# A change to a kernel

A Trainium2 kernel in Tile. Each change is traced through the code before it is run; then its result is given, and at the end why.

## The inputs

From the reference program:

~~~python
D_MODEL = 2048
BATCH = 1
SEQ = 256
DEPTH = 2
DEC_BATCH = 1
DEC_SEQ = 64
PAST_LEN = 256
CHUNK = 64
N_EVEN = (DEPTH + 1) // 2
N_ODD = DEPTH // 2
EPS = 1e-6
SSM_HEAD_DIM = 64
SSM_INNER = D_MODEL
SSM_HEADS = SSM_INNER // SSM_HEAD_DIM
SSM_GROUPS = 4
SSM_STATE = 128
SSM_CONV = 4
SSM_CONV_DIM = SSM_INNER + 2 * SSM_GROUPS * SSM_STATE
ATT_HEAD_DIM = 64
ATT_INNER = D_MODEL
ATT_HEADS = ATT_INNER // ATT_HEAD_DIM
ATT_KV_HEADS = 8
ATT_GROUP = ATT_HEADS // ATT_KV_HEADS
KV_DIM = ATT_KV_HEADS * ATT_HEAD_DIM
WINDOW = 128
CONV_WIDTH = 2 * D_MODEL
SHORT_CONV = 3
EVEN_PROJ = 2 * SSM_INNER + 2 * SSM_GROUPS * SSM_STATE + SSM_HEADS + 2 * ATT_INNER + 2 * KV_DIM
EVEN_MIX = SSM_INNER + ATT_INNER
kernel_name = "hybrid_ssd_swa_shortconv_stream_step"
_drawn_inputs = setup_inputs
def setup_inputs(seed: int = 0) -> dict:
    key = jax.random.key(seed)
    ks = jax.random.split(key, 32)
    def nrm(k, shape, s=1.0):
        return s * jax.random.normal(k, shape, jnp.float32)
    D = D_MODEL
    dt0 = jnp.exp(jax.random.uniform(ks[13], (N_EVEN, SSM_HEADS), jnp.float32, math.log(1e-3), math.log(1e-1)))
    return {
        'x_prompt': nrm(ks[0], (BATCH, SEQ, D)),
        'x_sample': nrm(ks[1], (DEC_BATCH, DEC_SEQ, D)),
        'c_prompt': nrm(ks[2], (BATCH, D)),
        'c_sample': nrm(ks[3], (DEC_BATCH, D)),
        'cache_k': nrm(ks[4], (N_EVEN, DEC_BATCH, WINDOW, ATT_KV_HEADS, ATT_HEAD_DIM)),
        'cache_v': nrm(ks[5], (N_EVEN, DEC_BATCH, WINDOW, ATT_KV_HEADS, ATT_HEAD_DIM)),
        'state_conv_a': nrm(ks[6], (N_EVEN, DEC_BATCH, SSM_CONV - 1, SSM_CONV_DIM)),
        'state_ssm': nrm(ks[7], (N_EVEN, DEC_BATCH, SSM_HEADS, SSM_HEAD_DIM, SSM_STATE), 0.1),
        'state_conv_c': nrm(ks[8], (N_ODD, DEC_BATCH, SHORT_CONV - 1, CONV_WIDTH)),
        'w_ada': nrm(ks[9], (DEPTH, D, 3 * D), D ** -0.5),
        'b_ada': nrm(ks[10], (DEPTH, 3 * D), 0.01),
        'norm_pre': 1.0 + nrm(ks[11], (DEPTH, D), 0.1),
        'norm_post': 1.0 + nrm(ks[12], (DEPTH, D), 0.1),
        'w_in_even': nrm(ks[14], (N_EVEN, D, EVEN_PROJ), D ** -0.5),
        'conv_a_w': nrm(ks[15], (N_EVEN, SSM_CONV, SSM_CONV_DIM), SSM_CONV ** -0.5),
        'conv_a_b': nrm(ks[16], (N_EVEN, SSM_CONV_DIM), 0.1),
        'dt_bias': dt0 + jnp.log(-jnp.expm1(-dt0)),
        'a_log': jnp.log(jax.random.uniform(ks[17], (N_EVEN, SSM_HEADS), jnp.float32, 1.0, 16.0)),
        'd_skip': 1.0 + nrm(ks[18], (N_EVEN, SSM_HEADS), 0.1),
        'norm_ssm': 1.0 + nrm(ks[19], (N_EVEN, SSM_INNER), 0.1),
        'sinks': nrm(ks[20], (N_EVEN, ATT_HEADS)),
        'w_out_even': nrm(ks[21], (N_EVEN, EVEN_MIX, D), EVEN_MIX ** -0.5),
        'w_in_odd': nrm(ks[22], (N_ODD, D, 4 * CONV_WIDTH), D ** -0.5),
        'conv_c_w': nrm(ks[23], (N_ODD, SHORT_CONV, CONV_WIDTH), SHORT_CONV ** -0.5),
        'w_out_odd': nrm(ks[24], (N_ODD, CONV_WIDTH, D), CONV_WIDTH ** -0.5),
    }
def setup_inputs(seed=0):
    import zlib
    import numpy as np
    out = dict(_drawn_inputs(seed))
    spreads = {}
    factors = {'sinks': 8.0}
    for name, (base, spread) in spreads.items():
        noise = np.random.default_rng([zlib.crc32(name.encode()), seed]).standard_normal(out[name].shape)
        drawn = base * np.exp(spread * noise) if base else spread * noise
        out[name] = __import__('jax').numpy.asarray(drawn.astype(out[name].dtype))
    for name, factor in factors.items():
        out[name] = (out[name] * factor).astype(out[name].dtype)
    return out
~~~

## The kernel

This version passes the check below.

~~~python
from contextlib import ExitStack
import concourse.bass as bass
import concourse.tile as tile
from concourse import mybir
from concourse.masks import make_identity
from concourse._compat import with_exitstack
F32 = mybir.dt.float32
F32R = mybir.dt.float32r
I32 = mybir.dt.int32
AF = mybir.ActivationFunctionType
ALU = mybir.AluOpType
AX = mybir.AxisListType
PSUM = bass.MemoryType.PSUM
D = 2048
KT = D // 128
TP, TS = 256, 64
T = TP + TS
NH = 32
NEG = -1.0e30
EPS = 1e-6
LOOK = 2
SPE = 18
AHEAD = 3
RATE_A, RATE_B, RATE_C, RATE_D = 0.55, 0.2, 0.6, 0.14
SEGS = ((0, 0, TP), (1, TP, T))
@with_exitstack
def hybrid_stream_step(ctx: ExitStack, tc: tile.TileContext, i, o):
    nc = tc.nc
    V, S, G, PE = nc.vector, nc.scalar, nc.gpsimd, nc.tensor
    const = ctx.enter_context(tc.tile_pool(name="const", bufs=1))
    wp = ctx.enter_context(tc.tile_pool(name="wp", bufs=3))
    act = ctx.enter_context(tc.tile_pool(name="act", bufs=21))
    psm = ctx.enter_context(tc.tile_pool(name="psm", bufs=3, space=PSUM))
    pss = ctx.enter_context(tc.tile_pool(name="pss", bufs=4, space=PSUM))
    psa = ctx.enter_context(tc.tile_pool(name="psa", bufs=1, space=PSUM))
    dram = ctx.enter_context(tc.tile_pool(name="dram", bufs=1, space=bass.MemoryType.DRAM))
    wk = ctx.enter_context(tc.tile_pool(name="wk", bufs=2))
    ev = ExitStack()
    sp = [ev.enter_context(tc.tile_pool(name="spe", bufs=SPE)), 512]
    def gtile(name, dt=F32):
        return act.tile([128, 4, T], dt, tag="G", name=name)
    def stile(shape, name):
        t = sp[0].tile([128, sp[1]], F32, tag="S", name=name)
        n = 1
        for d in shape[1:]:
            n *= d
        t = t[:, 0:n]
        if len(shape) == 3:
            t = t.rearrange("p (a b) -> p a b", a=shape[1])
        return t[0 : shape[0]]
    def mmps(name):
        return psm.tile([128, T], F32, tag="mm", name=name)
    def sps(shape, name):
        return pss.tile(shape, F32, tag="sm", name=name)
    def load(name, ap, pool=None, eng=None):
        t = (pool or const).tile(list(ap.shape), F32, name=name)
        (eng or nc.sync).dma_start(t, ap)
        return t
    cT = load("cT", i["cT"])
    xin = [gtile(f"x{g}") for g in range(4)]
    for g in range(4):
        nc.sync.dma_start(xin[g], i["xT"][:, 4 * g : 4 * g + 4, :])
    w0 = [act.tile([128, 4, 256], F32, tag="G", name=f"w0_{n}") for n in range(8)]
    for n in range(4):
        nc.sync.dma_start(w0[n], i["wada0"][n])
    early = [wp.tile([128, 16, 128], F32, tag="w", name=f"early{n}") for n in range(2)]
    for n in range(2):
        nc.sync.dma_start(early[n][:, 0:8, :], i["ws1"][0][n])
    for n in range(4, 8):
        nc.sync.dma_start(w0[n], i["wada0"][n])
    bada = load("bada", i["badaT"], eng=G)
    gpre = load("gpre", i["gpreT"], eng=G)
    gpost = load("gpost", i["gpostT"], eng=G)
    V.tensor_scalar(bada[:, :, 1, :], bada[:, :, 1, :], 1.0, None, op0=ALU.add)
    ident = const.tile([128, 128], F32, name="ident")
    make_identity(nc, ident)
    ones = const.tile([128, 128], F32, name="ones")
    V.memset(ones, 1.0)
    tri = const.tile([128, 128], F32, name="tri")
    G.affine_select(tri, ones, pattern=[[1, 128]], base=0, channel_multiplier=-1, compare_op=ALU.is_ge, fill=0.0)
    cs = const.tile([128, KT, 32], F32, name="cs")
    V.memset(cs, 0.0)
    S.activation(cs[:, :, 0:2], cT, AF.Silu)
    es = const.tile([128, 2, 32], F32, name="es")
    V.memset(es, 0.0)
    for s in range(2):
        V.memset(es[:, s, s : s + 1], 1.0)
    jobs, tasks, wait = [], [], [0]
    side = {"gen": None, "rate": 0.0, "due": 0.0}
    def tick():
        if side["gen"]:
            side["due"] += side["rate"]
            while side["due"] >= 1.0:
                side["due"] -= 1.0
                if next(side["gen"], None) is None:
                    side["gen"] = None
                    break
        if tasks:
            wait[0] -= 1
            if wait[0] <= 0:
                step()
    def step():
        w = next(tasks[0], None)
        if w is None:
            tasks.pop(0)
            w = 1
        wait[0] = w
    def run():
        for _ in jobs.pop(0)():
            tick()
    def flush():
        while jobs:
            run()
    def finish_tasks():
        while tasks:
            step()
    def finish_side():
        while side["gen"] and next(side["gen"], None) is not None:
            pass
        side["gen"] = None
    def split(dst_h, dst_l, src):
        S.activation(dst_h, src, AF.Copy)
        V.tensor_tensor(dst_l, src, dst_h.bitcast(F32), op=ALU.subtract)
    def block(src, name, entries, h, pool=wp):
        if early:
            w = early.pop(0)
        else:
            w = pool.tile([128, 16 if pool is wp else 8, 128], F32, tag="w" if pool is wp else "G", name=name)
            nc.sync.dma_start(w[:, 0 : len(entries), :], src)
        for hf in range(len(entries) // 8):
            wh = wp.tile([128, 8, 128], F32R, tag="wh", name=f"{name}h{hf}")
            wl = wp.tile([128, 8, 128], F32R, tag="wl", name=f"{name}l{hf}")
            split(wh, wl, w[:, 8 * hf : 8 * hf + 8, :])
            def mm(wh=wh, wl=wl, part=entries[8 * hf : 8 * hf + 8]):
                for n, (get, kt, st, en, then) in enumerate(part):
                    ps = get()
                    xh, xl = h[0][kt // 4][:, kt % 4, :], h[1][kt // 4][:, kt % 4, :]
                    PE.matmul(ps, lhsT=wh[:, n, :], rhs=xh, start=st, stop=False)
                    PE.matmul(ps, lhsT=wh[:, n, :], rhs=xl, start=False, stop=False)
                    PE.matmul(ps, lhsT=wl[:, n, :], rhs=xh, start=False, stop=en)
                    if then:
                        then(ps)
                    if n % 4 == 3:
                        yield
            jobs.append(mm)
            while len(jobs) > LOOK:
                run()
    def once(name, make=mmps):
        got = []
        def get():
            if not got:
                got.append(make(name))
            return got[0]
        return get
    def unit(src, name, h, then):
        get = once("p" + name)
        block(src, "w" + name, [(get, k, k == 0, k == 15, then if k == 15 else None) for k in range(16)], h)
    def pair(src, name, h, k0, then):
        en = []
        for n in range(2):
            get = once(f"p{name}{n}")
            en += [(get, k0 + k, k == 0, k == 7, then[n] if k == 7 else None) for k in range(8)]
        block(src, "w" + name, en, h)
    mod = [const.tile([128, 3, KT, 2], F32, name=f"mod{l}") for l in range(2)]
    ada_ps = {}
    def ada_pe(l, b, sub, make=None, end=True, raw=None):
        if sub == 0:
            ada_ps[b] = make(f"adap{b}")[:, 0:128] if make else psa.tile([128, 128], F32, tag="ada", name=f"adap{l}_{b}")
        ps = ada_ps[b]
        w = raw
        if raw is None:
            w = wp.tile([128, 4, 512], F32, tag="w", name=f"adaw{l}_{b}_{sub}")
            nc.sync.dma_start(w, i["wada"][l, b, sub])
        for k in range(4):
            kt = 4 * sub + k
            for q in range(4):
                PE.matmul(ps[32 * q : 32 * q + 32, :], lhsT=cs[:, kt, :],
                          rhs=(w[k] if raw else w[:, k, :])[:, 128 * q : 128 * q + 128],
                          start=kt == 0, stop=kt == 15)
        if sub == 3 and end:
            ada_end(l, b, ps)
    def ada_side(blocks):
        kts = [(l, b, kt) for l, b in blocks for kt in range(16)]
        raw = {}
        def fetch(n):
            if n < len(kts):
                l, b, kt = kts[n]
                raw[n] = stile([128, 512], f"adas{l}_{b}_{kt}")
                nc.sync.dma_start(raw[n], i["wada"][l, b, kt // 4, :, kt % 4, :])
        for n in range(AHEAD):
            fetch(n)
        yield 1
        acc = None
        for n, (l, b, kt) in enumerate(kts):
            fetch(n + AHEAD)
            w = raw.pop(n)
            if kt == 0:
                acc = [stile([128, 512], f"adac{l}_{b}_{s}") for s in range(2)]
            for s in range(2):
                c = cs[:, kt, s : s + 1]
                if kt == 0:
                    V.tensor_scalar(acc[s], w, c, None, op0=ALU.mult)
                else:
                    V.scalar_tensor_tensor(acc[s], w, c, acc[s], op0=ALU.mult, op1=ALU.add)
            if kt == 15:
                ps = psa.tile([128, 128], F32, tag="ada", name=f"adap{l}_{b}")
                for s in range(2):
                    for q in range(4):
                        PE.matmul(ps[32 * q : 32 * q + 32, :], lhsT=es[:, s, :],
                                  rhs=acc[s][:, 128 * q : 128 * q + 128], start=s == 0, stop=s == 1)
                ada_end(l, b, ps)
            yield 1
    def ada_end(l, b, ps, one=None):
        row = wk.tile([128, 128], F32, tag="arow", name=f"adar{l}_{b}_{one}")
        nr = 128 if one is None else 64
        S.activation(row[0:nr], ps[0:nr], AF.Copy)
        pt = sps([128, 128], f"adat{l}_{b}_{one}")
        PE.transpose(pt[:, 0:nr], row[0:nr], ident[0:nr, 0:nr])
        got = pt.rearrange("p (q s) -> p q s", q=4)[:, :, 0:2]
        if one is not None:
            for m in range(2):
                V.tensor_scalar(mod[0][:, m, one, :], got[:, m, :], bada[:, 0, m, one : one + 1],
                                gpre[:, 0, one : one + 1] if m else 1.0, op0=ALU.add, op1=ALU.mult)
        elif b < 8:
            dst = mod[l][:, 0:2, 2 * b : 2 * b + 2, :]
            bia = bada[:, l, 0:2, 2 * b : 2 * b + 2]
            V.tensor_tensor(dst, got.rearrange("p (m t) s -> p m t s", m=2),
                            bia.unsqueeze(3).to_broadcast([128, 2, 2, 2]), op=ALU.add)
            V.tensor_tensor(dst[:, 1], dst[:, 1],
                            gpre[:, l, 2 * b : 2 * b + 2].unsqueeze(2).to_broadcast([128, 2, 2]),
                            op=ALU.mult)
        else:
            t0 = 4 * (b - 8)
            dst = mod[l][:, 2, t0 : t0 + 4, :]
            V.tensor_tensor(dst, got, bada[:, l, 2, t0 : t0 + 4].unsqueeze(2).to_broadcast([128, 4, 2]),
                            op=ALU.add)
            V.tensor_tensor(dst, dst, gpost[:, l, t0 : t0 + 4].unsqueeze(2).to_broadcast([128, 4, 2]),
                            op=ALU.mult)
    TB = ((0, 0, 128), (128, 0, 128), (192, 64, 64))
    def rstd(ps, n, name, table=False):
        v = wk.tile([128, 3], F32, tag="rv", name=name + "v")
        vh = wk.tile([128, 3], F32, tag="rh", name=name + "h")
        y = wk.tile([128, 3], F32, tag="ry", name=name + "y")
        t = wk.tile([128, 3], F32, tag="rt", name=name + "t")
        V.tensor_scalar(v, ps, 1.0 / n, EPS, op0=ALU.mult, op1=ALU.add)
        V.tensor_scalar(vh, ps, -0.5 / n, -0.5 * EPS, op0=ALU.mult, op1=ALU.add)
        if table:
            S.activation(t, v, AF.Sqrt)
            V.reciprocal(y, t)
        else:
            V.tensor_scalar(t.bitcast(I32), v.bitcast(I32), 1, None, op0=ALU.logical_shift_right)
            V.tensor_scalar(y.bitcast(I32), t.bitcast(I32), -1.0, float(0x5F3759DF), op0=ALU.mult, op1=ALU.add)
        for _ in range(1 if table else 3):
            V.tensor_tensor(t, y, y, op=ALU.mult)
            V.tensor_tensor(t, t, vh, op=ALU.mult)
            V.scalar_tensor_tensor(y, t, 1.5, y, op0=ALU.add, op1=ALU.mult)
        dg = wk.tile([128, 3, 128], F32, tag="dg", name=name + "d", bufs=1)
        pb = sps([128, T], name + "b")
        for b, (t0, c0, n_) in enumerate(TB):
            V.tensor_scalar(dg[:, b, :], ident, y[:, b : b + 1], None, op0=ALU.mult)
            PE.matmul(pb[:, t0 + c0 : t0 + c0 + n_], lhsT=ones, rhs=dg[:, b, c0 : c0 + n_], start=True, stop=True)
        return pb
    def by_token(acc, name, one):
        ps = sps([128, 3], name)
        for b, (t0, _, _) in enumerate(TB):
            PE.matmul(ps[:, b : b + 1], lhsT=acc[:, t0 : t0 + 128], rhs=one, start=True, stop=True)
        return ps
    def sumsq(acc, t, first, name):
        sq = stile([128, T], name)
        S.activation(sq, t, AF.Square)
        if first:
            V.tensor_copy(acc, sq)
        else:
            V.tensor_tensor(acc, acc, sq, op=ALU.add)
    def modulate(xt, rs, l, k0, nk, h):
        for kt in range(k0, k0 + nk):
            g, k = kt // 4, kt % 4
            if k == 0:
                h[0].append(gtile(f"hh{l}_{g}", F32R))
                h[1].append(gtile(f"hl{l}_{g}", F32R))
            t = stile([128, T], f"mt{l}_{kt}")
            for s, a, b in SEGS:
                sc, sh = mod[l][:, 1, kt, s : s + 1], mod[l][:, 0, kt, s : s + 1]
                hi = h[0][g][:, k, a:b]
                V.scalar_tensor_tensor(t[:, a:b], xt[g][:, k, a:b], sc, rs[:, a:b], op0=ALU.mult, op1=ALU.mult)
                S.activation(hi, t[:, a:b], AF.Identity, bias=sh)
                V.scalar_tensor_tensor(h[1][g][:, k, a:b], t[:, a:b], sh, hi.bitcast(F32),
                                       op0=ALU.add, op1=ALU.subtract)
    first = [(0, b, sub) for b in range(8) for sub in range(4)]
    sums = [stile([128, T], f"ss{n}") for n in range(2)]
    for k in range(KT):
        sumsq(sums[k % 2], xin[k // 4][:, k % 4, :], k < 2, f"ss0_{k}")
    acc0 = sums[0]
    V.tensor_tensor(acc0, acc0, sums[1], op=ALU.add)
    rsb = stile([128, T], "rsb")
    S.activation(rsb, rstd(by_token(acc0, "ss0t", ones[:, 0:1]), D, "r0"), AF.Copy)
    del first[0:4]
    del first[-4:]
    def ada_first(t):
        ps = psa.tile([128, 128], F32, tag="ada", name=f"adaf{t}")
        for kt in range(16):
            for q in range(2):
                PE.matmul(ps[32 * q : 32 * q + 32, :], lhsT=cs[:, kt, :],
                          rhs=w0[4 * t + kt // 4][:, kt % 4, 128 * q : 128 * q + 128], start=kt == 0, stop=kt == 15)
        ada_end(0, 0, ps, t)
    ada_first(0)
    ep = ev.enter_context(tc.tile_pool(name="ep", bufs=1))
    kT = [stile([128, 448], f"kT{p}") for p in range(4)]
    vt = [stile([128 if n < 3 else 64, 512], f"vt{n}") for n in range(4)]
    for p in range(4):
        G.dma_start(kT[p][:, 256:384], i["cachekT"][:, p, :])
    G.dma_start(vt[2], i["cachev"])
    sinks = load("sinks", i["sinksT"], ep, G)
    cw = load("cw", i["convaw"], ep, G)
    cb = load("cb", i["convab"], ep, G)
    dskip = load("dskip", i["dskipT"], ep, G)
    nssm = load("nssm", i["normssm"], ep, G)
    dtb = load("dtb", i["dtb"], ep, G)
    cprev = load("cprev", i["cprev"], ep, G)
    alog = ep.tile([128, NH], F32, name="alog")
    G.dma_start(alog, i["alog"].to_broadcast([128, NH]))
    nca = ep.tile([128, 24, 2, 3], F32, name="nca")
    h0 = ([], [])
    acc = [gtile(f"acc{g}") for g in range(2)]
    qps = {p: act.tile([128, 5, 4, 64], F32, tag="G", name=f"q{p}") for p in range(2)}
    gps = {p: gtile(f"g{p}") for p in range(2)}
    PIECES = ((0, 1), (1, 1), (2, 2), (4, 4), (8, 4), (12, 4))
    def start_unit(n, ps, j):
        g, u = n // 4, n % 4
        if g < 2:
            a = dst = acc[g][:, u, :]
        elif g % 2 == 0:
            a = dst = qps[g // 2 - 1][:, :, u, :]
            ps = ps.rearrange("p (c t) -> p c t", c=5)
        else:
            a = dst = gps[g // 2 - 1][:, u, :]
        if j == 0:
            S.activation(a, ps, AF.Copy)
            return
        end = j == len(PIECES) - 1
        if end and g == 0:
            for s0, s1, d0 in ((0, 256, 0), (256, 320, 384)):
                V.tensor_tensor(kT[u][:, d0 : d0 + s1 - s0], ps[:, s0:s1], a[:, s0:s1], op=ALU.add)
            G.dma_start(o["nk"][:, u, 0, :], kT[u][:, 128:256])
            G.dma_start(o["nk"][:, u, 1, :], kT[u][:, 320:448])
            return
        if end and g == 1:
            dst = stile([128, T], f"vT{u}")
        V.tensor_tensor(dst, ps, a, op=ALU.add)
        if end and g == 1:
            for m, t0, nt in ((0, 0, 128), (1, 128, 128), (3, 256, 64)):
                pt = sps([128, 128], f"vp{u}_{m}")
                PE.transpose(pt[0:nt, :], dst[:, t0 : t0 + nt], ident)
                S.activation(vt[m][:, 128 * u : 128 * u + 128], pt[0:nt, :], AF.Copy)
    modulate(xin, rsb, 0, 0, 1, h0)
    for j, (k0, nk) in enumerate(PIECES):
        nxt = PIECES[j + 1] if j + 1 < len(PIECES) else None
        left = [2 * nxt[1] if nxt and j else 0]
        aside = j == len(PIECES) - 2
        if aside:
            left[0] -= 4
        if j == 1:
            side["gen"], side["rate"] = ada_side([(0, b) for b in range(7, 8)]), .2
        total = left[0]
        def then(n, ps, j=j, left=left, total=total, nxt=nxt):
            start_unit(n, ps, j)
            if j == 0 and n == 8:
                ada_first(1)
                modulate(xin, rsb, 0, 1, 1, h0)
            while left[0] and (total - left[0]) < total * (n + 1) / 19:
                ada_pe(*first.pop(0))
                left[0] -= 1
                if not left[0] and not aside:
                    modulate(xin, rsb, 0, *nxt, h0)
            if aside and n == 17:
                finish_side()
                modulate(xin, rsb, 0, *nxt, h0)
        src = i["ws1"][k0] if nk == 1 else i["ws2"] if nk == 2 else i["ws4"][k0 // 4 - 1]
        nu = 8 if nk == 1 else 16 // nk
        for g in range(24 // nu):
            en = []
            for u in range(nu):
                n = nu * g + u
                get = once(f"s{j}_{n}")
                en += [(get, k0 + k, k == 0, k == nk - 1,
                        (lambda ps, n=n, f=then: f(n, ps)) if k == nk - 1 else None) for k in range(nk)]
            block(src[g], f"ws{j}{g}", en, h0, act if j == 1 else wp)
    side["gen"] = ada_side([(0, b) for b in range(8, 12)] + [(1, b) for b in range(5)])
    later = [(1, b, sub) for b in range(5, 8) for sub in range(4)]
    side["rate"] = RATE_A
    CH = (
        (0, 0, 64, 0, ((0, 64),)),
        (64, 0, 128, 0, ((0, 128),)),
        (128, 0, 192, 0, ((0, 128), (1, 64))),
        (192, 64, 192, 64, ((0, 128), (1, 128))),
        (256, 256, 192, 0, ((2, 128), (3, 64))),
    )
    yah, yal = [None] * 4, [None] * 4
    def attention(p):
        qp, gp = qps.pop(p), gps.pop(p)
        S.activation(gp, gp, AF.Silu)
        ya = gtile(f"ya{p}")
        sk = sinks[:, p, :]
        prs = {}
        def scores(c):
            q0, k0, nk, c0, vb = CH[c]
            nm = f"{p}_{c}"
            ss = [sps([128, 2, 256], f"s{nm}{h}") for h in range(2)]
            for u in range(2):
                for h in range(2):
                    PE.matmul(ss[h][:, u, 0:nk], lhsT=qp[64 * h : 64 * h + 64, c, 2 * u : 2 * u + 2, :],
                              rhs=kT[p][64 * h : 64 * h + 64, k0 : k0 + nk], start=True, stop=True)
            mx = wk.tile([128, 4], F32, tag="mx", bufs=4, name=f"mx{nm}")
            for h in range(2):
                V.tensor_reduce(mx[:, 2 * h : 2 * h + 2], ss[h][:, :, 0:nk], axis=AX.X, op=ALU.max)
            V.scalar_tensor_tensor(mx, mx, 0.125, sk, op0=ALU.mult, op1=ALU.max)
            V.tensor_scalar(mx, mx, -1.0, None, op0=ALU.mult)
            pe = wk.tile([128, 4], F32, tag="es", bufs=4, name=f"es{nm}")
            V.tensor_tensor(pe, sk, mx, op=ALU.add)
            pr = [stile([128, 2, 256], f"pr{nm}{h}") for h in range(2)]
            sm = wk.tile([128, 4], F32, tag="sum", bufs=4, name=f"sum{nm}")
            for u in range(4):
                S.activation(pr[u // 2][:, u % 2, c0 : c0 + nk], ss[u // 2][:, u % 2, 0:nk], AF.Exp,
                             bias=mx[:, u : u + 1], scale=0.125, accum_out=sm[:, u : u + 1])
            S.activation(pe, pe, AF.Exp)
            if c0:
                for h in range(2):
                    G.memset(pr[h][:, :, 0:c0], 0.0)
            V.tensor_tensor(sm, sm, pe, op=ALU.add)
            V.reciprocal(sm, sm)
            for h in range(2):
                V.tensor_tensor(pr[h][:, :, c0 : c0 + nk], pr[h][:, :, c0 : c0 + nk],
                                sm[:, 2 * h : 2 * h + 2].unsqueeze(2).to_broadcast([128, 2, nk]), op=ALU.mult)
            prs[c] = pr
        def turn(c):
            pr = prs.pop(c)
            pts = []
            for n, (_, kk) in enumerate(CH[c][4]):
                pp = sps([128, 4, 128], f"pt{p}_{c}{n}")
                for u in range(4):
                    PE.transpose(pp[0:kk, u, :], pr[u // 2][:, u % 2, 128 * n : 128 * n + kk], ident)
                pt = stile([128, 4, 128], f"pts{p}_{c}{n}")
                (S.activation(pt[0:kk], pp[0:kk], AF.Copy) if n == 0 else V.tensor_copy(pt[0:kk], pp[0:kk]))
                pts.append(pt)
            prs[c] = pts
        def values(c):
            pts, q0, vb = prs.pop(c), CH[c][0], CH[c][4]
            po = sps([128, 4, 64], f"o{p}_{c}")
            for n, (b, kk) in enumerate(vb):
                for h in range(2):
                    d0 = 128 * p + 64 * h
                    PE.matmul(po[64 * h : 64 * h + 64], lhsT=vt[b][0:kk, d0 : d0 + 64],
                              rhs=pts[n][0:kk, 2 * h : 2 * h + 2, :], start=n == 0, stop=n == len(vb) - 1)
            V.tensor_tensor(ya[:, :, q0 : q0 + 64], po, gp[:, :, q0 : q0 + 64], op=ALU.mult)
        for n in range(7):
            if n < 5:
                scores(n)
            yield 1
            if n >= 2:
                values(n - 2)
            yield 1
            if 1 <= n < 6:
                turn(n - 1)
            yield 1
        yah[p], yal[p] = gtile(f"yah{p}", F32R), gtile(f"yal{p}", F32R)
        split(yah[p], yal[p], ya)
    wie = i["wie"]
    flush()
    G.dma_start(o["nv"][0], vt[1])
    G.dma_start(o["nv"][1, 0:64], vt[2][64:128, :])
    G.dma_start(o["nv"][1, 64:128], vt[3])
    tasks += [attention(0), attention(1)]
    for p in range(2, 4):
        qps[p] = act.tile([128, 5, 4, 64], F32, tag="G", name=f"q{p}")
        gps[p] = gtile(f"g{p}")
        for r in range(8):
            def then(ps, p=p, r=r):
                if r < 4:
                    S.activation(qps[p][:, :, r, :], ps.rearrange("p (c t) -> p c t", c=5), AF.Copy)
                else:
                    S.activation(gps[p][:, r - 4, :], ps, AF.Copy)
                if r == 7:
                    tasks.append(attention(p))
            unit(wie[8 * p - 16 + r], f"q{p}{r}", h0, then)
    BL = ((0, 128), (128, 128), (256, 64))
    acs_b = dram.tile([3, NH, 128], F32, name="acs_b")
    acs_t = dram.tile([NH, T], F32, name="acs_t")
    dt = ep.tile([128, 3, NH], F32, name="dt")
    acum = ep.tile([128, 3, NH], F32, name="acum")
    te = ep.tile([128, 3, NH], F32, name="te")
    dec = ep.tile([128, 3, NH], F32, name="dec")
    def steps(ps):
        dtr = stile([32, T], "dtr")
        V.tensor_scalar(dtr, ps[0:32, :], dtb[:, 0:1], None, op0=ALU.add)
        tasks.append(time_steps(dtr))
    def time_steps(dtr):
        yield 1
        pd = sps([128, 3, NH], "dtp")
        V.memset(dt, 0.0)
        for b, (t0, nt) in enumerate(BL):
            PE.transpose(pd[0:nt, b, :], dtr[:, t0 : t0 + nt], ident[0:32, 0:32])
            V.tensor_copy(dt[0:nt, b, :], pd[0:nt, b, :])
        yield 1
        e_ = stile([128, 3, NH], "spe")
        s_ = stile([128, 3, NH], "sps")
        q_ = stile([128, 3, NH], "spq")
        S.activation(e_, dt, AF.Abs)
        S.activation(e_, e_, AF.Exp, scale=-1.0)
        V.tensor_scalar(s_, e_, 2.0, None, op0=ALU.add)
        V.reciprocal(s_, s_)
        V.tensor_tensor(s_, s_, e_, op=ALU.mult)
        V.tensor_tensor(q_, s_, s_, op=ALU.mult)
        V.tensor_scalar(e_, q_, 2.0 / 17, 2.0 / 15, op0=ALU.mult, op1=ALU.add)
        for n in (13, 11, 9, 7, 5, 3, 1):
            V.tensor_tensor(e_, e_, q_, op=ALU.mult)
            V.tensor_scalar(e_, e_, 2.0 / n, None, op0=ALU.add)
        V.tensor_tensor(e_, e_, s_, op=ALU.mult)
        V.scalar_tensor_tensor(dt, dt, 0.0, e_, op0=ALU.max, op1=ALU.add)
        ealog = stile([128, NH], "ealog")
        S.activation(ealog, alog, AF.Exp)
        dta = stile([128, 3, NH], "dta")
        V.scalar_tensor_tensor(dta, dt, -1.0, ealog.unsqueeze(1).to_broadcast([128, 3, NH]),
                               op0=ALU.mult, op1=ALU.mult)
        V.memset(dta[64:128, 2, :], 0.0)
        yield 5
        acp = sps([128, 2, 3, NH], "acp")
        PE.matmul(acp[:, 0], lhsT=tri, rhs=dta, start=True, stop=True)
        PE.matmul(acp[:, 1], lhsT=ones, rhs=dta, start=True, stop=True)
        V.tensor_copy(acum, acp[:, 0])
        V.tensor_tensor(te, acp[:, 1], acum, op=ALU.subtract)
        S.activation(te, te, AF.Exp)
        S.activation(dec, acp[:, 1], AF.Exp)
        V.tensor_scalar(acum, acum, -1.0, None, op0=ALU.mult)
        atp = sps([32, T], "atp")
        for b, (t0, nt) in enumerate(BL):
            PE.matmul(atp[:, t0 : t0 + nt], lhsT=dta[0:nt, b, :], rhs=tri[0:nt, 0:nt], start=True, stop=True)
        at = stile([32, T], "acumT")
        V.tensor_copy(at, atp)
        G.dma_start(acs_t, at)
        for b, (t0, nt) in enumerate(BL):
            G.dma_start(acs_b[b, :, 0:nt], at[:, t0 : t0 + nt])
    unit(wie[16], "dt", h0, steps)
    bTs, cTs, xss, zs = {}, {}, {}, {}
    def conv(ci, dst):
        def then(ps):
            xp = stile([128, 326], f"xp{ci}")
            G.memset(xp[:, 0:3], 0.0)
            G.tensor_copy(xp[:, 259:262], cprev[:, ci, :])
            S.activation(xp[:, 3:259], ps[:, 0:256], AF.Copy)
            S.activation(xp[:, 262:326], ps[:, 256:320], AF.Copy)
            G.tensor_copy(nca[:, ci, 0, :], xp[:, 256:259])
            G.tensor_copy(nca[:, ci, 1, :], xp[:, 323:326])
            cv = stile([128, 323], f"cv{ci}")
            S.activation(cv, xp[:, 0:323], AF.Identity, scale=cw[:, ci, 0:1], bias=cb[:, ci : ci + 1])
            for n in range(1, 3):
                V.scalar_tensor_tensor(cv, xp[:, n : n + 323], cw[:, ci, n : n + 1], cv, op0=ALU.mult, op1=ALU.add)
            for d0, c0, n in ((0, 0, 256), (256, 259, 64)):
                V.scalar_tensor_tensor(dst[:, d0 : d0 + n], xp[:, c0 + 3 : c0 + 3 + n], cw[:, ci, 3:4],
                                       cv[:, c0 : c0 + n], op0=ALU.mult, op1=ALU.add)
        return then
    ysh, ysl = [None] * 4, [None] * 4
    def ssd(g):
        bT, cT_, xs, z = bTs.pop(g), cTs.pop(g), xss.pop(g), zs.pop(g)
        hs = slice(8 * g, 8 * g + 8)
        sgs, xds, xws, bts, hst = {}, {}, {}, {}, [None]
        y = gtile(f"y{g}")
        def fetch(b):
            t0, nt = BL[b]
            sgs[b] = [stile([128, 4, 128], f"sg{g}_{b}{n}")[0:nt, :, 0:nt] for n in range(2)]
            for n in range(2):
                sg = sgs[b][n]
                h0_ = 8 * g + 4 * n
                G.dma_start(sg, acs_b[b : b + 1, h0_ : h0_ + 4, 0:nt].to_broadcast([nt, 4, nt]))
                G.affine_select(sg, sg, pattern=[[0, 4], [1, nt]], base=0, channel_multiplier=-1,
                                compare_op=ALU.is_ge, fill=NEG)
        def decay(b):
            nt = BL[b][1]
            for n in range(2):
                for h in range(4):
                    hd = 8 * g + 4 * n + h
                    S.activation(sgs[b][n][:, h, :], sgs[b][n][:, h, :], AF.Exp, bias=acum[0:nt, b, hd : hd + 1])
        def inputs(b):
            t0, nt = BL[b]
            nm = f"{g}_{b}"
            bc = [nt, 8, 64]
            px = sps([128, 8, 64], "px" + nm)
            for n in range(4):
                PE.transpose(px[0:nt, 2 * n : 2 * n + 2, :], xs[:, n, t0 : t0 + nt], ident)
            xds[b] = stile([128, 8, 64], "xd" + nm)[0:nt]
            V.tensor_tensor(xds[b], px[0:nt], dt[0:nt, b, hs].unsqueeze(2).to_broadcast(bc), op=ALU.mult)
            xws[b] = stile([128, 8, 64], "xw" + nm)[0:nt]
            V.tensor_tensor(xws[b], xds[b], te[0:nt, b, hs].unsqueeze(2).to_broadcast(bc), op=ALU.mult)
            pb = sps([128, 128], "pb" + nm)
            PE.transpose(pb[0:nt], bT[:, t0 : t0 + nt], ident)
            bts[b] = wk.tile([128, 128], F32, tag="bt", name="bt" + nm)
            S.activation(bts[b][0:nt], pb[0:nt], AF.Copy)
        def mix(b):
            t0, nt = BL[b]
            pcb = sps([128, 128], f"cb{g}_{b}")
            PE.matmul(pcb[0:nt, 0:nt], lhsT=bT[:, t0 : t0 + nt], rhs=cT_[:, t0 : t0 + nt], start=True, stop=True)
            for sg in sgs[b]:
                V.tensor_tensor(sg, sg, pcb[0:nt, 0:nt].unsqueeze(1).to_broadcast([nt, 4, nt]), op=ALU.mult)
        def outputs(b):
            t0, nt = BL[b]
            xd, sg = xds.pop(b), sgs.pop(b)
            yc = y[:, :, t0 : t0 + nt]
            if b == 2:
                hst[0] = stile([128, 8, 64], f"hs{g}")
                G.dma_start(hst[0], i["ssmT"][:, hs, :])
            if b:
                po = sps([128, 4, 128], f"yo{g}_{b}")[:, :, 0:nt]
                for n in range(4):
                    PE.matmul(po[:, n, :], lhsT=hst[0][:, 2 * n : 2 * n + 2, :], rhs=cT_[:, t0 : t0 + nt],
                              start=True, stop=True)
                for n in range(2):
                    V.tensor_tensor(yc[:, 2 * n : 2 * n + 2], po[:, 2 * n : 2 * n + 2],
                                    ea[n][:, :, t0 - 128 : t0 - 128 + nt], op=ALU.mult)
            pd = sps([128, 4, 128], f"yd{g}_{b}")[:, :, 0:nt]
            for h in range(8):
                PE.matmul(pd[64 * (h % 2) : 64 * (h % 2) + 64, h // 2, :], lhsT=xd[:, h, :],
                          rhs=sg[h // 4][:, h % 4, :], start=True, stop=True)
            if b:
                V.tensor_tensor(yc, yc, pd, op=ALU.add)
            else:
                S.activation(yc, pd, AF.Copy)
        def states(b):
            nt = BL[b][1]
            pst = sps([128, 8, 64], f"st{g}_{b}")
            PE.matmul(pst, lhsT=bts.pop(b)[0:nt, :], rhs=xws.pop(b), start=True, stop=True)
            hn = stile([128, 8, 64], f"h{g}_{b}")
            if b:
                V.tensor_tensor(hn, hst[0], dec[:, b, hs].unsqueeze(2).to_broadcast([128, 8, 64]), op=ALU.mult)
                V.tensor_tensor(hn, hn, pst, op=ALU.add)
                G.dma_start(o["nssm"][:, b - 1, hs, :], hn)
            else:
                S.activation(hn, pst, AF.Copy)
            hst[0] = hn
        fetch(0)
        ea = [stile([128, 2, 192], f"ea{g}{n}") for n in range(2)]
        av = acs_t.rearrange("(c two) t -> two c t", two=2)
        for n in range(2):
            for h in range(2):
                G.dma_start(ea[n][64 * h : 64 * h + 64],
                            av[h : h + 1, 4 * g + 2 * n : 4 * g + 2 * n + 2, 128:T].to_broadcast([64, 2, 192]))
        S.activation(bT, bT, AF.Silu)
        S.activation(cT_, cT_, AF.Silu)
        S.activation(xs, xs, AF.Silu)
        S.activation(z, z, AF.Silu)
        inputs(0)
        yield 2
        fetch(1)
        yield 3
        decay(0)
        yield 1
        for n in range(2):
            S.activation(ea[n], ea[n], AF.Exp)
        mix(0)
        yield 1
        states(0)
        yield 1
        inputs(1)
        yield 1
        decay(1)
        outputs(0)
        yield 2
        fetch(2)
        mix(1)
        yield 2
        outputs(1)
        yield 1
        states(1)
        yield 1
        inputs(2)
        yield 1
        decay(2)
        yield 1
        mix(2)
        yield 2
        outputs(2)
        yield 1
        states(2)
        yield 1
        acc = stile([128, T], f"sa{g}")
        for n in range(4):
            V.scalar_tensor_tensor(y[:, n, :], xs[:, n, :], dskip[:, 4 * g + n : 4 * g + n + 1], y[:, n, :],
                                   op0=ALU.mult, op1=ALU.add)
            V.tensor_tensor(y[:, n, :], y[:, n, :], z[:, n, :], op=ALU.mult)
            sumsq(acc, y[:, n, :], n == 0, f"sa{g}{n}")
            yield 1
        yield 4
        rs = rstd(by_token(acc, f"sat{g}", ones[:, 0:1]), 512, f"rg{g}")
        yield 2
        ysh[g], ysl[g] = gtile(f"ysh{g}", F32R), gtile(f"ysl{g}", F32R)
        for n in range(4):
            V.scalar_tensor_tensor(y[:, n, :], y[:, n, :], nssm[:, 4 * g + n : 4 * g + n + 1], rs,
                                   op0=ALU.mult, op1=ALU.mult)
            split(ysh[g][:, n, :], ysl[g][:, n, :], y[:, n, :])
            if n == 1:
                yield 1
    woe = i["woe"]
    ot = [None] * 4
    def group_z(g):
        zs[g] = gtile(f"z{g}")
        for n in range(4):
            unit(wie[17 + 10 * g + n], f"z{g}{n}", h0,
                 lambda ps, g=g, n=n: S.activation(zs[g][:, n, :], ps, AF.Copy))
    def group_xbc(g):
        bTs[g], cTs[g], xss[g] = stile([128, T], f"bT{g}"), stile([128, T], f"cT{g}"), gtile(f"xs{g}")
        for n in range(6):
            f = conv(16 + g, bTs[g]) if n == 0 else conv(20 + g, cTs[g]) if n == 1 else conv(4 * g + n - 2, xss[g][:, n - 2, :])
            def then(ps, f=f, n=n):
                f(ps)
                if n == 5:
                    tasks.append(ssd(g))
            unit(wie[21 + 10 * g + n], f"x{g}{n}", h0, then)
    group_z(0)
    ya = (yah, yal)
    for n in range(KT):
        def then(ps, n=n):
            if n % 4 == 0:
                ot[n // 4] = gtile(f"o{n // 4}")
            S.activation(ot[n // 4][:, n % 4, :], ps, AF.Copy)
        if n == 0:
            jobs.append(lambda: iter(finish_tasks() or ()))
        unit(woe[n], f"oa{n}", ya, then)
    side["rate"] = RATE_B
    group_xbc(0)
    for g in range(1, 4):
        group_z(g)
        group_xbc(g)
    facc = wk.tile([128, T], F32, tag="facc", name="facc0", bufs=1)
    def close(n, l, ps):
        t = ot[n // 4][:, n % 4, :]
        V.tensor_tensor(t, ps, t, op=ALU.add)
        sumsq(facc, t, n == 0, f"fq{l}{n}")
        if n == KT - 3:
            S.activation(wk.tile([128, 1], F32, tag="rt", name=f"table{l}"), facc[:, 0:1], AF.Sqrt)
        for s, a, b in SEGS:
            S.activation(t[:, a:b], t[:, a:b], AF.Identity, scale=mod[l][:, 2, n, s : s + 1])
    def add(n, ps):
        t = ot[n // 4][:, n % 4, :]
        V.tensor_tensor(t, ps, t, op=ALU.add)
    ys = (ysh, ysl)
    for m in range(8):
        pair(i["wos"][0, m], f"os{m}", ys, 0, [lambda ps, n=2 * m + u: add(n, ps) for u in range(2)])
        if m == 0:
            side["rate"] = RATE_C
    jobs.append(lambda: iter(finish_tasks() or ()))
    xr = [gtile(f"xr{g}") for g in range(4)]
    for g in range(4):
        G.dma_start(xr[g], i["xT"][:, 4 * g : 4 * g + 4, :])
    for m in range(8):
        pair(i["wos"][1, m], f"ot{m}", ys, 8, [lambda ps, n=2 * m + u: close(n, 0, ps) for u in range(2)])
        if m in (0, 1, 2, 4, 6):
            ada_pe(*later.pop(0), make=mmps, end=True)
    finish_side()
    flush()
    G.dma_start(o["nca"], nca)
    ev.close()
    od = ctx.enter_context(tc.tile_pool(name="od", bufs=1))
    sp[:] = ctx.enter_context(tc.tile_pool(name="spo", bufs=11)), 512
    x1 = [od.tile([128, 4, T], F32, name=f"x1_{g}") for g in range(4)]
    ccw = load("ccw", i["convcw"], od, G)
    cprevc = load("cprevc", i["cprevc"], od, G)
    ncc = od.tile([128, 32, 2, 2], F32, name="ncc")
    def residual(l, xs, each, by):
        pe = [n for n in range(KT) if by[n] is PE]
        pa = {n: (mmps if m < 3 else lambda name: sps([128, T], name))(f"pa{n}") for m, n in enumerate(pe)}
        def start(ns):
            for n in ns:
                PE.matmul(pa[n], lhsT=ident, rhs=xs[n // 4][:, n % 4, :], start=True, stop=False)
        start(pe[0:2])
        sums = by_token(facc, f"rp{l}t", ones[:, 0:1])
        start(pe[2:])
        more(3)
        rs = rstd(sums, D, f"rp{l}", True)
        for n in range(KT):
            g, k = n // 4, n % 4
            t = ot[g][:, k, :]
            V.tensor_tensor(t, t, rs, op=ALU.mult)
            if n in pa:
                PE.matmul(pa[n], lhsT=ident, rhs=t, start=False, stop=True)
                S.activation(x1[g][:, k, :], pa[n], AF.Copy)
            else:
                by[n].tensor_tensor(x1[g][:, k, :], xs[g][:, k, :], t, op=ALU.add)
            each(n, x1[g][:, k, :])
    wio = i["wio"]
    yo = ([None] * 4, [None] * 4)
    live = {}
    def channels(c, n, ps):
        if n == 0:
            live["u"] = stile([128, T], f"u{c}")
            S.activation(live["u"], ps, AF.Copy)
        elif n == 1:
            u = live["u"]
            xp = stile([128, 324], f"cp{c}")
            G.memset(xp[:, 0:2], 0.0)
            G.tensor_copy(xp[:, 258:260], cprevc[:, c, :])
            V.tensor_tensor(xp[:, 2:258], ps[:, 0:256], u[:, 0:256], op=ALU.mult)
            V.tensor_tensor(xp[:, 260:324], ps[:, 256:320], u[:, 256:320], op=ALU.mult)
            G.tensor_copy(ncc[:, c, 0, :], xp[:, 256:258])
            G.tensor_copy(ncc[:, c, 1, :], xp[:, 322:324])
            cv = live["cv"] = stile([128, 322], f"cc{c}")
            V.tensor_scalar(cv, xp[:, 0:322], ccw[:, c, 0:1], None, op0=ALU.mult)
            for m in range(1, 3):
                V.scalar_tensor_tensor(cv, xp[:, m : m + 322], ccw[:, c, m : m + 1], cv, op0=ALU.mult, op1=ALU.add)
        elif n == 2:
            sg = live["sg"] = stile([128, T], f"sgg{c}")
            S.activation(sg, ps, AF.Silu)
            V.tensor_tensor(sg[:, 0:256], sg[:, 0:256], live["cv"][:, 0:256], op=ALU.mult)
            V.tensor_tensor(sg[:, 256:320], sg[:, 256:320], live["cv"][:, 258:322], op=ALU.mult)
        else:
            sg = live["sg"]
            V.tensor_tensor(sg, ps, sg, op=ALU.mult)
            split(yo[0][c // 4 % 4][:, c % 4, :], yo[1][c // 4 % 4][:, c % 4, :], sg)
    h1 = ([], [])
    p4 = [once(f"c0{n}", mmps if n < 2 else lambda name: sps([128, T], name)) for n in range(4)]
    def wc_block(j):
        en = []
        for n in range(4):
            en += [(p4[n], 4 * j + k, j == 0 and k == 0, j == 3 and k == 3,
                    (lambda ps, n=n: channels(0, n, ps)) if j == 3 and k == 3 else None) for k in range(4)]
        block(i["wc"][j], f"wc{j}", en, h1)
    pq = mmps("x1s")
    def square(n, t):
        sq = stile([128, T], f"x1q{n}")
        S.activation(sq, t, AF.Square)
        PE.matmul(pq, lhsT=ones, rhs=sq, start=n == 0, stop=n == KT - 1)
    def more(n=1):
        for _ in range(n):
            if later:
                ada_pe(*later.pop(0), make=mmps, end=False)
    more(1)
    residual(0, xr, square, [V, G] * 8)
    wc_block(0)
    row = stile([1, T], "x1row")
    V.tensor_copy(row, pq[0:1, :])
    sums = by_token(row, "r1t", ones[0:1, 0:1])
    more(3)
    rs = rstd(sums, D, "r1", True)
    assert not later
    for b in (6, 7):
        ada_end(1, b, ada_ps[b])
    modulate(x1, rs, 1, 0, 4, h1)
    side["gen"] = ada_side([(1, b) for b in range(8, 12)])
    side["rate"] = RATE_D
    for c in range(32):
        if c % 4 == 0:
            def fresh(c=c):
                for m in range(2):
                    yo[m][c // 4 % 4] = gtile(f"y{m}{c}", F32R)
                return iter(())
            jobs.append(fresh)
        if c == 0:
            for j in range(1, 4):
                wc_block(j)
                modulate(x1, rs, 1, 4 * j, 4, h1)
        else:
            for n in range(4):
                unit(wio[c - 1, n], f"c{c}{n}", h1, lambda ps, c=c, n=n: channels(c, n, ps))
        if c == 15:
            for n in range(KT):
                def then(ps, n=n):
                    if n % 4 == 0:
                        ot[n // 4] = gtile(f"oo{n // 4}")
                    S.activation(ot[n // 4][:, n % 4, :], ps, AF.Copy)
                unit(i["woo"][n, 0], f"od{n}", yo, then)
    facc = wk.tile([128, T], F32, tag="facc", name="facc1", bufs=1)
    jobs.append(lambda: iter(finish_side() or ()))
    for n in range(KT):
        unit(i["woo"][n, 1], f"oe{n}", yo, lambda ps, n=n: close(n, 1, ps))
    flush()
    G.dma_start(o["ncc"], ncc)
    def store(n, t):
        if n >= 12:
            nc.sync.dma_start(o["y"][:, n : n + 1, :], x1[3][:, n - 12 : n - 11, :])
        elif n % 2:
            nc.sync.dma_start(o["y"][:, n - 1 : n + 1, :], x1[n // 4][:, n % 4 - 1 : n % 4 + 1, :])
    residual(1, x1, store, [PE, G, V, G] * 3 + [PE, G, G, V])
def _layout(a):
    import numpy as np
    c = np.ascontiguousarray
    a = {k: np.asarray(v) for k, v in a.items()}
    def units(w, cols):
        k = w.shape[0] // 128
        return c(w.reshape(k, 128, w.shape[1])[:, :, cols].transpose(2, 1, 0, 3))
    def byfeat(v, *shape):
        return c(v.reshape(*shape, -1, 128).transpose(len(shape) + 1, *range(len(shape) + 1)))
    r = {}
    x = np.concatenate([a["x_prompt"][0], a["x_sample"][0]], 0)
    r["xT"] = c(x.reshape(T, KT, 128).transpose(2, 1, 0))
    cc = np.concatenate([a["c_prompt"], a["c_sample"]], 0)
    r["cT"] = c(cc.reshape(2, KT, 128).transpose(2, 1, 0))
    tiles = [[2 * b, 2 * b + 1, 16 + 2 * b, 17 + 2 * b] for b in range(8)]
    tiles += [[32 + 4 * b + n for n in range(4)] for b in range(4)]
    w = a["w_ada"].reshape(2, 4, 4, 128, 48, 128)
    r["wada"] = c(w[:, :, :, :, tiles, :].transpose(0, 4, 1, 3, 2, 5, 6)).reshape(2, 12, 4, 128, 4, 512)
    r["wada0"] = c(np.stack([w[0][:, :, :, [t, 16 + t], :] for t in range(2)]).transpose(0, 1, 3, 2, 4, 5)).reshape(
        8, 128, 4, 256)
    r["badaT"] = byfeat(a["b_ada"], 2, 3)
    r["gpreT"] = byfeat(a["norm_pre"], 2)
    r["gpostT"] = byfeat(a["norm_post"], 2)
    i128 = np.arange(128)
    z0, x0, d0 = 0, 2048, 2048 + 3072
    q0 = d0 + 32
    k0, v0, g0 = q0 + 2048, q0 + 2560, q0 + 3072
    d64 = np.arange(64)
    head = lambda p, rr: np.concatenate([((2 * p + h) * 4 + rr) * 64 + d64 for h in range(2)])
    cols = [k0 + 128 * p + i128 for p in range(4)] + [v0 + 128 * p + i128 for p in range(4)]
    for p in range(4):
        cols += [q0 + head(p, rr) for rr in range(4)] + [g0 + head(p, rr) for rr in range(4)]
    pad = a["w_in_even"].shape[2]
    cols += [np.concatenate([d0 + np.arange(32), np.full(96, pad)])]
    for g in range(4):
        cols += [z0 + 128 * (4 * g + n) + i128 for n in range(4)]
        cols += [x0 + 2048 + 128 * g + i128, x0 + 2560 + 128 * g + i128]
        cols += [x0 + 128 * (4 * g + n) + i128 for n in range(4)]
    wi = np.concatenate([a["w_in_even"][0], np.zeros((D, 1), np.float32)], 1)
    def pieces(w, nk):
        n = 16 // nk
        return w.reshape(-1, n, 128, n, nk, 128).transpose(3, 0, 2, 1, 4, 5).reshape(n, -1, 128, 16, 128)
    wu = units(wi, np.array(cols))
    r["ws1"] = c(wu[:24].reshape(3, 8, 128, 16, 128).transpose(3, 0, 2, 1, 4)[:2])
    r["ws2"] = c(pieces(wu[:24], 2)[1])
    r["ws4"] = c(pieces(wu[:24], 4)[1:])
    r["wie"] = wu[24:]
    r["sinksT"] = c(np.repeat(a["sinks"][0].reshape(4, 2, 2, 2, 1), 64, 4).transpose(3, 4, 0, 1, 2)).reshape(128, 4, 4)
    r["convaw"] = c(a["conv_a_w"][0].reshape(4, 24, 128).transpose(2, 1, 0))
    r["convab"] = c(a["conv_a_b"][0].reshape(24, 128).T)
    r["cprev"] = c(a["state_conv_a"][0, 0].reshape(3, 24, 128).transpose(2, 1, 0))
    r["dskipT"] = c(np.repeat(a["d_skip"][0], 64).reshape(16, 128).T)
    r["normssm"] = c(a["norm_ssm"][0].reshape(16, 128).T)
    r["dtb"] = c(a["dt_bias"].reshape(32, 1))
    r["alog"] = c(a["a_log"].reshape(1, 32))
    r["cachekT"] = c(a["cache_k"][0, 0].reshape(128, 4, 128).transpose(2, 1, 0))
    r["cachev"] = c(a["cache_v"][0, 0].reshape(128, 512))
    r["ssmT"] = c(a["state_ssm"][0, 0].transpose(2, 0, 1))
    wo = a["w_out_even"][0]
    rows = np.concatenate([2048 + head(p, rr) for p in range(4) for rr in range(4)])
    n16 = np.arange(D).reshape(16, 128)
    r["woe"] = units(wo[rows], n16)
    r["wos"] = c(pieces(units(wo[:2048], n16), 8))
    kinds = np.arange(16384).reshape(4, 32, 128)[[0, 2, 3, 1]].transpose(1, 0, 2).reshape(128, 128)
    wu = units(a["w_in_odd"][0], kinds)
    r["wio"] = wu[4:].reshape(31, 4, 128, 16, 128)
    r["wc"] = c(pieces(wu[0:4], 4)[:, 0])
    r["convcw"] = c(a["conv_c_w"][0].reshape(3, 32, 128).transpose(2, 1, 0))
    r["cprevc"] = c(a["state_conv_c"][0, 0].reshape(2, 32, 128).transpose(2, 1, 0))
    wo = a["w_out_odd"][0]
    r["woo"] = np.stack([units(wo[:2048], n16), units(wo[2048:], n16)], 1)
    return r
_OUTS = {
    "y": (128, KT, T),
    "nk": (128, 4, 2, 128),
    "nv": (2, 128, 512),
    "nca": (128, 24, 2, 3),
    "nssm": (128, 2, NH, 64),
    "ncc": (128, 32, 2, 2),
}
def kernel(**inputs):
    import numpy as np
    import concourse.bacc as bacc
    from concourse.bass_utils import run_bass_kernel_spmd
    nc = bacc.Bacc("TRN2", target_bir_lowering=False, num_devices=1)
    arrays = _layout(inputs)
    ins = {n: nc.dram_tensor(f"in_{n}", a.shape, F32, kind="ExternalInput").ap() for n, a in arrays.items()}
    outs = {n: nc.dram_tensor(f"out_{n}", s, F32, kind="ExternalOutput").ap() for n, s in _OUTS.items()}
    with tile.TileContext(nc) as tc:
        hybrid_stream_step(tc, ins, outs)
    res = run_bass_kernel_spmd(nc, [{f"in_{n}": a for n, a in arrays.items()}], core_ids=[0])
    r = {n: np.asarray(res.results[0][f"out_{n}"]) for n in _OUTS}
    c = np.ascontiguousarray
    y = r["y"].transpose(2, 1, 0).reshape(T, D)
    nk = r["nk"].transpose(2, 3, 1, 0).reshape(2, 1, 1, 128, 8, 64)
    nv = r["nv"].reshape(2, 1, 1, 128, 8, 64)
    nca = r["nca"].transpose(2, 3, 1, 0).reshape(2, 1, 1, 3, 3072)
    nssm = r["nssm"].transpose(1, 2, 3, 0).reshape(2, 1, 1, 32, 64, 128)
    ncc = r["ncc"].transpose(2, 3, 1, 0).reshape(2, 1, 1, 2, 4096)
    first, second = ([c(v[s]) for v in (nk, nv, nca, nssm, ncc)] for s in range(2))
    return (c(y[None, :TP]), c(y[None, TP:]), *first, *second)
~~~

## The check

Each version is built for the chip and then run in the instruction-level simulator with its race detector on. The run must end, and the outputs must be finite and agree with the reference within bounds. A version can fail by a data race, a semaphore race, a deadlock, NaN or inf, wrong values, a read of memory that it has not written, or a refusal by the build. The simulator fills memory that was never written with NaN and refuses most reads of bytes that still belong to an earlier tile. Tile gives a tile its slot at its first write; tiles of one tag take their slots in the order in which the code first writes them, while other ready work may be reordered; a deadlock over slots is found when the kernel is built.

## Change 1, to the kernel above

~~~diff
--- before.py
+++ after.py
@@ -21,7 +21,7 @@
 LOOK = 2
 SPE = 18
 AHEAD = 3
-RATE_A, RATE_B, RATE_C, RATE_D = 0.55, 0.2, 0.6, 0.14
+RATE_0, RATE_A, RATE_B, RATE_C, RATE_D = 0.24, 0.55, 0.2, 0.6, 0.14
 SEGS = ((0, 0, TP), (1, TP, T))
 @with_exitstack
 def hybrid_stream_step(ctx: ExitStack, tc: tile.TileContext, i, o):
@@ -360,7 +360,7 @@
         if aside:
             left[0] -= 4
         if j == 1:
-            side["gen"], side["rate"] = ada_side([(0, b) for b in range(7, 8)]), .2
+            side["gen"], side["rate"] = ada_side([(0, 7)]), RATE_0
         total = left[0]
         def then(n, ps, j=j, left=left, total=total, nxt=nxt):
             start_unit(n, ps, j)
@@ -384,7 +384,7 @@
                 get = once(f"s{j}_{n}")
                 en += [(get, k0 + k, k == 0, k == nk - 1,
                         (lambda ps, n=n, f=then: f(n, ps)) if k == nk - 1 else None) for k in range(nk)]
-            block(src[g], f"ws{j}{g}", en, h0, act if j == 1 else wp)
+            block(src[g], f"ws{j}{g}", en, h0, act if j < 2 else wp)
     side["gen"] = ada_side([(0, b) for b in range(8, 12)] + [(1, b) for b in range(5)])
     later = [(1, b, sub) for b in range(5, 8) for sub in range(4)]
     side["rate"] = RATE_A
~~~

### Trace

1. The diff in order.
 - Hunk 1 adds the constant `RATE_0 = 0.24`; the other four rates keep their values.
 - Hunk 2 writes `(0, 7)` literally in place of the range, which yields the same list, and moves the side rate from .2 to 0.24. It touches when `adas`/`adac` tiles (tag "S", 18 slots) and the `psa` tile (tag "ada", 1 slot) are emitted.
 - Hunk 3 sends the weight blocks of j=0 to `act` (tag "G", 21 slots) instead of `wp` (tag "w").

2. Shapes for j=0. Here `nk` is 1 and `nu` is 8, so there are three blocks of 8 entries. `early.pop(0)` serves g=0 and g=1 whatever the pool. Only g=2 makes a new tile, `[128, 8, 128]` F32, 4096 bytes in a slot of 4·320·4 = 5120. `w[:, 0:8, :]` is filled by `ws1[0][2]`, which is `[128, 8, 128]`. The split loop runs 8//8 = 1 time, reading exactly 0:8. All bytes read are written, so no unwritten half is touched.

3. Do the "G" slots run out? First writes in code order: `x0..3`, `w0_0..7` (12), `hh0_0`, `hl0_0` (14), then `ws02` as the 15th. Appending its job makes three, so g=0 runs and writes `acc0`, `acc1` (17). At j=1, `ws10` is the 18th; g=1 then runs: `q0` (19), `ada_first(1)`, `g0` (20). `ws11` is the 21st; g=2 writes `q1` and `g1` (22, 23), and `ws12` is the 24th.
 By the 22nd, `w0_0..3` were read by `ada_first(0)`, `w0_4..7` by `ada_first(1)`, and `ws02`, `ws10` by their splits. All those reads precede it in code and need no later "G" tile. Live tiles in code order peak at or below 15 once the blocks begin, so no wait here can circle.

4. Last trips for "G": `hh0_1`, `hl0_1` come in j=2, after all `w0` and the j=0 blocks are dead. Three x, two h, six accumulators plus two is 13. This closes. Tag "w" merely loses one tenant.

5. Can the faster side job reach its `psa` tile while `ada_pe` holds the single "ada" slot? `ada_pe` opens at sub 0 and closes at sub 3. The side job needs its tile at kt=15, its 17th `next`. Ticks after the generator starts: pending j=0 jobs 2+2 = 4; j=1, 3·2 = 6 (10); j=2, 3·4 = 12 (22); j=3, 24 (46). In j=4 each unit gives one tick, so 17 precede `then` of n=17: 63.
 63·0.24 = 15.12, so 15 advances: the prefetch plus kt 0..13. The old rate gave 12. The tile is therefore still made in `finish_side()` at n=17.

6. Is `ada_pe` closed by then? In j=4 `total` is 4, and the fourth pop needs 4(n+1)/19 > 3, first true at n=14. Block 6 ends there and its slot is released through `ada_end`. `first` holds 24 entries: 4+8+8+4, all consumed. At n=17 the slot has no open accumulation; the forced end then writes `mod` for kt 14 and 15 before `modulate(12, 4)`.

7. Does the leftover matter? `due` remains near 0.12 instead of 0.6, and `tick` does not add while the generator is None. The next side job shifts by at most one advance. Its consumers are `close`, much later, and blocks (1, 0..4), completed by `finish_side()` before `ev.close()`. `later` uses `mmps`, so no new rival for `psa` appears.

8. Could the shift lock the "S" slots in attention? Held: four `kT`, four `vt`; attention up to 6 (`pr` of two chunks, two `pts`); side up to three `adas` and two `adac`: 19 against 18. Prefetched `adas` need only ready vector operations into an existing `acc`, so those can go ahead and free slots. At a block boundary the next `acc` would be queued behind, but the two old `adac` are freed: 8+6+3 = 17. Either phase leaves room, so the shift does not create the cycle.

9. During j=1..4 "S" holds four `kT`, `vt2`, `rsb`, up to four `adas`, two `adac` and a few `mt`, below 18. Prefetching sooner keeps the same AHEAD of 3.

10. Weighing: arithmetic is unchanged, with the same products in the same order. The riskiest new access is the sync-queue load of `ws02` into "G"; being the 15th of 21 it waits for no slot, and `w0` reads free the later ones. The rate keeps the side job off `psa` until `finish_side()` at n=17. The slight phase shift over "S" leaves a small doubt. The forecast is a pass.

Verdict before the run: it passes the check (chance of passing: 88 in 100).

### Result

The version passed the check.

## Why change 1 passed

A near version deadlocked:

~~~text
DeadlockException: Deadlock detected!
Tile adap0_7_1955 (needed by I-1956, InstMatmult from kernel.py::209) is waiting for a slot of tag 'ada' of pool 'psa' (bufs=1); all of that tag's slots are held by adap0_6_1800.
Tile ws51h1_2346 (needed by I-2348, InstActivation from kernel.py::122) is waiting for a slot of tag 'wh' of pool 'wp' (bufs=3); all of that tag's slots are held by ws50h0_2242, ws50h1_2274, ws51h0_2308.
Tile ws54_2556 (needed by I-2557, InstDMACopy from kernel.py::129) is waiting for a slot of tag 'w' of pool 'wp' (bufs=3); all of that tag's slots are held by ws51_2306, ws52_2384, ws53_2490.
[cut]
~~~

From that version to this one:

~~~diff
--- before.py
+++ after.py
@@ -22,5 +22,5 @@
 SPE = 18
 AHEAD = 3
-RATE_A, RATE_B, RATE_C, RATE_D = 0.55, 0.2, 0.6, 0.14
+RATE_0, RATE_A, RATE_B, RATE_C, RATE_D = 0.24, 0.55, 0.2, 0.6, 0.14
 SEGS = ((0, 0, TP), (1, TP, T))
 @with_exitstack
@@ -361,5 +361,5 @@
             left[0] -= 4
         if j == 1:
-            side["gen"], side["rate"] = ada_side([(0, b) for b in range(7, 8)]), .32
+            side["gen"], side["rate"] = ada_side([(0, 7)]), RATE_0
         total = left[0]
         def then(n, ps, j=j, left=left, total=total, nxt=nxt):
@@ -385,5 +385,5 @@
                 en += [(get, k0 + k, k == 0, k == nk - 1,
                         (lambda ps, n=n, f=then: f(n, ps)) if k == nk - 1 else None) for k in range(nk)]
-            block(src[g], f"ws{j}{g}", en, h0, act if j == 1 else wp)
+            block(src[g], f"ws{j}{g}", en, h0, act if j < 2 else wp)
     side["gen"] = ada_side([(0, b) for b in range(8, 12)] + [(1, b) for b in range(5)])
     later = [(1, b, sub) for b in range(5, 8) for sub in range(4)]
~~~

The tight place is tag `ada` of `psa`, one slot, shared by `ada_pe` and `ada_side`. In the j=4 piece, `ada_pe` opens block 6 at n=0 and adds its last part at n=14, where `ada_end` reads the tile. The side job needs its own `psa` tile on its 17th advance: one prefetch, then kt 0 to 15.

From the generator's start, 4+6+12+24 = 46 ticks pass before j=4, and each unit there adds one. At .32 the 17th advance falls on tick 54 (54 × .32 = 17.28), just after n=7. Block 6 then still lacks the parts popped at n=9 and n=14. So `ada_end` of block 7 is emitted before `ada_end` of block 6. Both write a `row` of tag `arow`, and tiles of one tag are first written in code order. The row of block 6, whose copy is the last read of `adap0_6`, therefore waits behind the row of block 7, which needs `adap0_7`, so the slot cannot be freed. The matmuls of block 6 themselves were not stuck: the `w` slots are held by `ws51` to `ws53`, later in code than the block's `adaw` tiles, so those tiles had already been read. That is the message's first line: `adap0_7` waits for the slot held by `adap0_6`. The waiting `ws51h1` and `ws54` tiles are likely consequences.

With `RATE_0 = 0.24`, 63 ticks before the `then` of n=17 give 15.12, so 15 advances. `finish_side()` makes the tile at n=17, after n=14 has closed block 6. The rule is in the code (`bufs=1` and emission order) and in the message. Moving `ws02` to `act` changes no tick.

On a chip. No chip run of this version is shown, and a pass in the simulator leaves that open.

The trace in hindsight. Steps 5 and 6 decided it, and their counts recount correctly: 46, 63, 15 advances, and n=14.

Step 8 is false in "up to three `adas`". `fetch(n + AHEAD)` runs before tile n is read, so four are held, as step 9 itself says. Its 19 is therefore 20, and "8+6+3 = 17" is 18 before the two new `adac`. "Either phase leaves room" did not follow from that count. The pass settles that doubt: attention and the side job did not lock the "S" slots at this phase.

The pass also settles the "G" question of steps 3 and 4.

To carry over. When the rate of a side job that shares a one-slot PSUM tag with another accumulation changes, count the ticks to its first write of that tag. Check that this write is emitted after the other accumulation's last write and its read.
